# A change to a kernel

A Trainium2 kernel in raw Bass. Each change is traced through the code before it is run; then its result is given, and at the end why.

## The inputs

From the reference program:

~~~python
D_MODEL = 1024
BATCH = 1
SEQ = 1024
DEPTH = 1
CHUNK = 64
GDN_HEADS = 4
GDN_DK = 128
GDN_DV = 128
GDN_CONV = 4
SWA_Q_HEADS = 8
SWA_KV_HEADS = 2
SWA_HEAD_DIM = 64
WINDOW = 128
WIN_CHUNKS = WINDOW // CHUNK
D_MIX = GDN_HEADS * GDN_DV + SWA_Q_HEADS * SWA_HEAD_DIM
GDN_QKV = 2 * GDN_HEADS * GDN_DK + GDN_HEADS * GDN_DV
GDN_Z = GDN_HEADS * GDN_DV
SWA_Q = SWA_Q_HEADS * SWA_HEAD_DIM
SWA_KV = SWA_KV_HEADS * SWA_HEAD_DIM
D_PROJ = GDN_QKV + GDN_Z + 2 * GDN_HEADS + SWA_Q + 2 * SWA_KV
N_GROUPS = 4
EXPERTS_PER_GROUP = 4
N_EXPERTS = N_GROUPS * EXPERTS_PER_GROUP
TOP_K = 2
D_EXPERT = 256
EPS = 1e-6
kernel_name = "hybrid_gdn_swa_sink_hier_moe"
_drawn_inputs = setup_inputs
def setup_inputs(seed: int = 0) -> dict:
    key = jax.random.key(seed)
    ks = jax.random.split(key, 20)
    f32 = jnp.float32
    nrm = lambda k, shape, s: jax.random.normal(k, shape, f32) * s
    dt = jnp.exp(jax.random.uniform(ks[4], (DEPTH, GDN_HEADS), f32, np.log(1e-3), np.log(1e-1)))
    return {
        "x": jax.random.normal(ks[0], (BATCH, SEQ, D_MODEL), f32),
        "attn_norm_g": 1.0 + nrm(ks[1], (DEPTH, D_MODEL), 0.02),
        "w_in": nrm(ks[2], (DEPTH, D_MODEL, D_PROJ), D_MODEL ** -0.5),
        "conv_w": nrm(ks[3], (DEPTH, GDN_CONV, GDN_QKV), GDN_CONV ** -0.5),
        "gdn_a_log": jnp.log(jax.random.uniform(ks[5], (DEPTH, GDN_HEADS), f32, 1.0, 16.0)),
        "gdn_dt_bias": dt + jnp.log(-jnp.expm1(-dt)),
        "gdn_out_norm_g": 1.0 + nrm(ks[6], (DEPTH, GDN_DV), 0.02),
        "swa_q_norm_g": 1.0 + nrm(ks[7], (DEPTH, SWA_HEAD_DIM), 0.02),
        "swa_k_norm_g": 1.0 + nrm(ks[8], (DEPTH, SWA_HEAD_DIM), 0.02),
        "swa_sinks": nrm(ks[9], (DEPTH, SWA_Q_HEADS), 0.5),
        "w_out": nrm(ks[10], (DEPTH, D_MIX, D_MODEL), D_MIX ** -0.5),
        "ffn_norm_g": 1.0 + nrm(ks[11], (DEPTH, D_MODEL), 0.02),
        "w_group": nrm(ks[12], (DEPTH, D_MODEL, N_GROUPS), D_MODEL ** -0.5),
        "b_group": nrm(ks[13], (DEPTH, N_GROUPS), 0.01),
        "w_expert": nrm(ks[14], (DEPTH, D_MODEL, N_EXPERTS), D_MODEL ** -0.5),
        "b_expert": nrm(ks[15], (DEPTH, N_EXPERTS), 0.01),
        "w_gate_up": nrm(ks[16], (DEPTH, N_EXPERTS, D_MODEL, 2 * D_EXPERT), D_MODEL ** -0.5),
        "w_down": nrm(ks[17], (DEPTH, N_EXPERTS, D_EXPERT, D_MODEL), D_EXPERT ** -0.5),
    }
def setup_inputs(seed=0):
    import zlib
    import numpy as np
    out = dict(_drawn_inputs(seed))
    spreads = {}
    factors = {'attn_norm_g': 2.721,
     'gdn_out_norm_g': 13.13,
     'swa_q_norm_g': 8.0,
     'swa_k_norm_g': 8.0,
     'swa_sinks': 8.0,
     'b_group': 64.0,
     'b_expert': 64.0,
     'ffn_norm_g': 8.0}
    for name, (base, spread) in spreads.items():
        noise = np.random.default_rng([zlib.crc32(name.encode()), seed]).standard_normal(out[name].shape)
        drawn = base * np.exp(spread * noise) if base else spread * noise
        out[name] = __import__('jax').numpy.asarray(drawn.astype(out[name].dtype))
    for name, factor in factors.items():
        out[name] = (out[name] * factor).astype(out[name].dtype)
    return out
~~~

## The kernel

This version passes the check below. Parts that the changes do not touch are left out, as marked.

~~~python
from collections import namedtuple
from contextlib import ExitStack
import numpy as np
import concourse.bass as bass
from concourse import mybir
F32 = mybir.dt.float32
I32 = mybir.dt.int32
ALU = mybir.AluOpType
ACT = mybir.ActivationFunctionType
# ... lines 10 to 16 stand in the diff
KD = D // P
H = 4
HP = H * P
DPROJ = 2824
QH, KVH, DH = 8, 2, 64
GRP = QH // KVH
CH = 64
QK = (QH + KVH) * DH
Z0, AL0, BE0, SQ0 = 0, HP, HP + H, HP + 2 * H
SK0 = SQ0 + QH * DH
SV0 = SK0 + KVH * DH
TAIL = SV0 + KVH * DH
CHUNKS = [(0, 512), (512, 512), (1024, 512), (1536, 512), (2048, 512), (2560, 264)]
# ... lines 30 to 33 left out
GROUPS, EPG, NE, DE = 4, 4, 16, 256
NL = GROUPS + NE
TOPK = 2
SLOT_TILES = (TOPK * T - NE) // P + NE
LEVELS = [2, 4, 8, 16, 32, 64]
RSQRT_MAGIC = 0x5F3759DF
NSMALL = 15
VF, VS, VB, VL = 17, 12, 38, 12
BIG = 1e30
def build(nc, x, attn_norm_g, w_in, conv_w, a_log, dt_bias, out_norm_g, q_norm_g, k_norm_g, sinks,
          w_out, ffn_norm_g, w_group, b_group, w_expert, b_expert, w_gate_up, w_down, out, dbg=None):
    with ExitStack() as ctx:
        def sb(name, shape, dt=F32):
# ... lines 47 to 55 stand in the diff
        ones = sb("ones", [P])
        upper = sb("upper", [P])
        upper_strict = sb("upper_strict", [P])
        level_mask = sb("level_mask", [1 + len(LEVELS), P])
        gain1 = sb("gain1", [KD])
        gain2 = sb("gain2", [KD])
        cw = sb("cw", [KW, 3 * H])
        rows = sb("rows", [2 * DH + P + 3 * H + QH + NL])
        GQ, GO, DT, AL, SI, BL = np.cumsum([0, 2 * DH, P, H, H, QH]).tolist()
        gqk = rows[:, GQ:GQ + 2 * DH]
        g_out = rows[:, GO:GO + P]
        dtb = rows[:, DT:DT + H]
        neg_a = rows[:, AL:AL + H]
# ... lines 69 to 72 left out
        xt = sb("xt", [D])
# ... lines 74 to 94 left out
        S = sb("S", [H, P])
# ... lines 96 to 102 left out
        def part(*shape):
            n = int(np.prod(shape))
            a = free[:, taken[0]:taken[0] + n]
            taken[0] += n
            assert taken[0] <= KD * DPROJ
            if len(shape) == 2:
                return a.rearrange("p (a b) -> p a b", a=shape[0])
            if len(shape) == 3:
                return a.rearrange("p (a b c) -> p a b c", a=shape[0], b=shape[1])
            return a
        wgu = [part(KD, 2 * DE) for _ in range(2)]
        wdn = [part(DE // P, D) for _ in range(2)]
        hg = [part(D) for _ in range(2)]
        hgT = [part(KD, P) for _ in range(2)]
        yo = [part(D) for _ in range(2)]
        tnh, glu, gluT = part(DE), part(DE), part(DE // P, P)
        gmax, m1, m2, sump, gate1, gate2, seen = [part(NT) for _ in range(7)]
        og, es, e1, e2 = [part(NT, GROUPS) for _ in range(4)]
        ex = part(NT * GROUPS + NT)
        prod, pick1, pick2, both_picks = [part(NT, GROUPS, EPG) for _ in range(4)]
        run, slot = part(NT + 1, NE), part(NT, NE)
        over = part(NE, NT)
        tiles_of, tiles_to, base = part(NE), part(NE), part(NE)
        slots = part(TOPK * NT)
        slots_i, mod_i, div_i = [part(TOPK * NT).bitcast(I32) for _ in range(3)]
        mod_f, div_f = part(TOPK * NT), part(TOPK * NT)
        iota_i = part(P).bitcast(I32)
        iota_f, tok_f = part(P), part(NT)
        step_f = part(NT)
# ... lines 132 to 143 stand in the diff
        xr = sc[:, :, :].rearrange("p h n -> p (h n)")
        yT, hT2, r, o, o2, kd = pT, pT, vt, X, Y, kn
        pm = [ctx.enter_context(nc.psum_tensor(f"pm{i}", [P, 512], F32)) for i in range(8)]
        def heads(bank, n=P):
            return bank[:, 0:4 * n].rearrange("p (h n) -> p h n", h=4)
        def wide(ap4, n=P):
            return ap4.unsqueeze(2).broadcast_to([P, ap4.shape[1], n])
        L = sems("gain1_loaded consts_loaded ident_made masks_made weights_ready dve_consts x_loaded xr_loaded mid_stored masked")
        w_loaded = [ctx.enter_context(nc.semaphore(f"w_loaded{c}")) for c in range(NC_)]
        wo_loaded = ctx.enter_context(nc.semaphore("wo_loaded"))
        F = sems("ssx_ready h_scaled h_turned hT_ready chunk_done chunk_copied turned ci_copied halo_ready conv_step"
                 " conv_done tanh_ready qkvT_ready sq_ready swa_squared swa_gained qkn_ready u_ready"
                 " exp_ready ln_ready la_ready tz_ready hz_ready gsz_ready front_step scale_step")
        B = sems("kv_turned small_done gi_done kn_ready vt_ready kn_turned knT_ready diff_ready dT_exp dT_ready"
                 " eg_ready kk_done qk_done aT_ready qkT_ready aTm_ready xT0_ready x0_turned x0_copied y_done"
                 " y_copied z_done zt_done x_updated xT_updated ks_done r_ready v0_done v_ready o2_done kd_ready s_done s_updated"
# ... lines 160 to 175 stand in the diff
            with eng.Fori(1, SLOT_TILES // 2 - 1) as u:
                step(2 * u + 1, 1, u)
                step(2 * u + 2, 0, u + 1)
# ... lines 179 to 184 stand in the diff
        def run_tiles(start, front, body, late, eng):
            start(0)
            front(0)
            body(0, 1, None, 2)
            with eng.Fori(1, NT - 2) as i:
                body(i, i + 1, i - 1, i + 2)
            body(NT - 2, NT - 1, NT - 3, None)
            body(NT - 1, None, NT - 2, None)
            late(NT - 1)
        @block.sync
        def _(sp):
            def col(ap1, n):
                return ap1.rearrange("(k p) -> p k", p=P)
# ... lines 198 to 213 left out
            sp.dma_start(xt[:, :], x[0, 0:P, :]).then_inc(L.x_loaded, 16)
            def load_w(c):
                c0, n = CHUNKS[c]
                sp.dma_start(w_sb[:, :, c0:c0 + n],
                             w_in[0, :, c0:c0 + n].rearrange("(k p) n -> p k n", p=P)).then_inc(w_loaded[c], 16)
            sp.dma_start(gain1[:, :], attn_norm_g[0].rearrange("(k p) -> p k", p=P),
                         allow_slow_non_contiguous=True).then_inc(L.gain1_loaded, 16)
            load_w(0)
            for dst, src in small:
                sp.dma_start(dst, src, allow_slow_non_contiguous=True).then_inc(L.consts_loaded, 16)
            def load_rest(t):
                load_w(1)
                load_w(2)
                load_x(1)
                for c in range(3, NC_):
                    load_w(c)
                sp.dma_start(wo_sb[:, :, :], w_out[0].rearrange("(k p) n -> p k n", p=P)).then_inc(wo_loaded, 16)
            def load_x(t):
                if later(t):
                    sp.wait_ge(F.h_turned, t)
# ... lines 234 to 240 stand in the diff
                if nn is not None:
                    load_x(nn)
                if pv is not None:
                    store(pv)
# ... lines 245 to 252 stand in the diff
                    return
                with sp.If(n_used > m):
                    whole()
                with sp.Else():
                    sign()
            def load_w1(m, b):
                e = sp.value_load(texp[0:1, bass.ds(m, 1)], min_val=0, max_val=NE - 1)
                def load(dst, src):
                    if not isinstance(m, int) or m > 1:
                        sp.wait_ge(M.gu_done, m - 1)
                    sp.dma_start(dst, src).then_inc(w1_loaded[b], 16)
                if_used(m, lambda: load(wgu[b], w_gate_up[0, bass.ds(e, 1)].rearrange("o (k p) n -> p (o k) n", p=P)),
                        lambda: load(wgu[b][0:1, 0, :], w_gate_up[0, 0, 0:1, :]))
            def load_w2(m, b):
                e = sp.value_load(texp[0:1, bass.ds(m, 1)], min_val=0, max_val=NE - 1)
                def load(dst, src):
                    if not isinstance(m, int) or m > 1:
                        sp.wait_ge(M.down_done, 2 * m - 2)
# ... lines 271 to 280 stand in the diff
            load_w2(0, 0)
            load_w1(1, 1)
            load_w2(1, 1)
            load_w1(2, 0)
# ... lines 285 to 303 stand in the diff
                return pe.matmul(o_, lhsT=l_, rhs=r_, start=start, stop=stop, skip_group_check=True)
            def turn(o_, in_):
                return pe.transpose(o_, in_, ident[:, :])
            def turn_h(t):
                pe.wait_ge(F.h_scaled, t + 1)
                if not isinstance(t, int) or t:
                    pe.wait_ge(F.chunk_copied, 6 * t)
                for k in range(KD):
                    ins = turn(pm[k // 4][:, (k % 4) * P:(k % 4 + 1) * P], xt[:, k * P:(k + 1) * P])
                ins.then_inc(F.h_turned, 1)
            def project(t, c):
                c0, n = CHUNKS[c]
                if c < 2:
# ... lines 317 to 325 left out
                for k in range(KD):
                    ins = mm(pm[BANK[c]][:, 0:n], hT[:, k, :], w_sb[:, k, c0:c0 + n], k == 0, k == KD - 1)
# ... lines 328 to 354 left out
            def out_half(t, n):
                pe.wait_ge(B.yT_ready, t + 1)
                for k in range(KD):
                    ins = mm(pm[6 + n][:, :], yT[:, k, :], wo_sb[:, k, n * 512:(n + 1) * 512], k == 0, k == KD - 1)
# ... lines 359 to 364 left out
            def logits(t):
                pe.wait_ge(B.hT2_ready, 2 * t + 2)
                for k in range(KD):
                    ins = mm(pm[6][:, 0:NL], hT2[:, k, :], w_rt[:, k, :], k == 0, k == KD - 1)
# ... lines 369 to 375 left out
            def body(t, nx, pv, nn):
                if not later(t):
                    pe.wait_ge(wo_loaded, 16)
                    pe.wait_ge(L.masks_made, 1)
                    pe.wait_ge(L.consts_loaded, 16 * NSMALL)
# ... lines 381 to 399 left out
                for h in range(H):
                    ins = mm(pm[5][:, h * P:(h + 1) * P], la[:, h:h + 1].broadcast_to([P, P]), upper[:, :])
                ins.then_inc(B.gi_done, 1)
                mm(pm[4][:, 8:8 + H], upper[:, :], la)
                mm(pm[4][:, 12:12 + H], ones[:, :], la)
                pe.wait_ge(F.sq_ready, t + 1)
                for h in range(2 * H):
                    ins = mm(pm[4][:, h:h + 1], ctmp[:, h, :], ones[:, 0:1])
# ... lines 408 to 418 left out
                for h in range(H):
                    ins = mm(pm[3][:, h * P:(h + 1) * P], knT[:, h, :], knT[:, h, :])
                ins.then_inc(B.kk_done, 1)
                pe.wait_ge(B.diff_ready, t + 1)
                for h in range(H):
                    ins = mm(pm[5][:, h * P:(h + 1) * P], knT[:, h, :], qkvT[:, h, :])
# ... lines 425 to 434 left out
                for l in range(n):
# ... lines 436 to 440 left out
                    for h in range(H):
                        ins = mm(pm[3][:, h * P:(h + 1) * P], aTm[:, l % 2, h, :], X[:, h, :])
                    ins.then_inc(B.y_done, 1)
                    if l == 0:
                        if later(t):
                            pe.wait_ge(B.s_updated, t)
                        for h in range(H):
                            ins = mm(pm[4][:, h * P:(h + 1) * P], knT[:, h, :], S[:, h, :])
# ... lines 449 to 475 left out
                    if l < n - 1:
                        for h in range(H):
                            ins = mm(pm[2][:, h * P:(h + 1) * P], XT[:, h, :], Y[:, h, :])
                    else:
                        for h in range(H):
                            ins = mm(pm[2][:, h * P:(h + 1) * P], qkvT[:, h, :], S[:, h, :])
# ... lines 482 to 484 left out
                    for h in range(H):
                        ins = mm(pm[5][:, h * P:(h + 1) * P], Y[:, h, :], XT[:, h, :])
                    ins.then_inc(B.zt_done, 1)
                    if l == 2:
                        pe.wait_ge(B.qT_ready, t + 1)
                        pe.wait_ge(B.kWin_ready, t + 1)
                        mm(pm[6][:, 0:P], ident[:, :], ident[:, :])
                        for kv in range(KVH):
                            for half in range(2):
# ... lines 494 to 496 left out
                                for g in range(GRP):
                                    ins = mm(pm[6 + kv][half * CH:(half + 1) * CH, g * P:(g + 1) * P],
# ... lines 499 to 502 left out
                for half in range(2):
                    for h in range(QH):
                        kv, g = h // GRP, h % GRP
                        ins = mm(pm[6 + kv][half * CH:(half + 1) * CH, g * (DH + 1):(g + 1) * (DH + 1)],
# ... lines 507 to 510 left out
                for h in range(H):
                    ins = mm(pm[3][:, h * P:(h + 1) * P], XT[:, h, :], r[:, h, :])
# ... lines 513 to 517 left out
                for h in range(H):
                    ins = mm(pm[5][:, h * P:(h + 1) * P], kd[:, h, :], V[:, h, :])
                ins.then_inc(B.s_done, 1)
                for h in range(H):
                    ins = mm(pm[4][:, h * P:(h + 1) * P], qkT[:, h, :], V[:, h, :])
                ins.then_inc(B.o2_done, 1)
                if nn is not None:
                    project(nn, 0)
            pe.wait_ge(L.ident_made, 1)
            run_tiles(start, front, body, late, pe)
            pe.wait_ge(R.picks, 1)
            picks = both_picks.rearrange("p t g e -> p (t g e)")
            mm(pm[0][:, 0:P], upper_strict[:, :], picks)
# ... lines 531 to 537 stand in the diff
            def if_used(m, products, nothing):
                if isinstance(m, int) and m < NE:
                    products()
                    return
                with pe.If(n_used > m):
                    products()
                with pe.Else():
                    nothing()
            def turn_rows(m, b, u):
                pe.wait_ge(gathered[b], 16 * u + 16)
                if later(m):
                    pe.wait_ge(M.hT_ready, 2 * m)
                for k in range(KD):
                    ins = turn(pm[k // 4][:, (k % 4) * P:(k % 4 + 1) * P], hg[b][:, k * P:(k + 1) * P])
                ins.then_inc(M.turned, 1)
            def gate_up(m, b, u):
                pe.wait_ge(M.hT_ready, 2 * m + 2)
                pe.wait_ge(w1_loaded[b], 16 * u + 16)
                def products():
                    for k in range(KD):
                        ins = mm(pm[2 + b][:, :], hgT[b][:, k, :], wgu[b][:, k, :], k == 0, k == KD - 1)
                    ins.then_inc(M.gu_done, 1)
                def nothing():
                    mm(pm[2 + b][:, 0:4], ident[:, :], ident[:, 0:4]).then_inc(M.gu_done, 1)
                if_used(m, products, nothing)
            def down(m, b, u):
                pe.wait_ge(M.glu_ready, m + 1)
                for k in range(DE // P):
                    ins = turn(pm[4][:, k * P:(k + 1) * P], glu[:, k * P:(k + 1) * P])
                ins.then_inc(M.glu_turned, 1)
                pe.wait_ge(w2_loaded[b], 16 * u + 16)
                if later(m):
                    pe.wait_ge(M.y0_ready, m)
                    pe.wait_ge(M.y1_ready, m)
                pe.wait_ge(M.gluT_ready, m + 1)
                def products():
                    for n in range(2):
                        for k in range(DE // P):
                            ins = mm(pm[6 + n][:, :], gluT[:, k, :], wdn[b][:, k, n * 512:(n + 1) * 512], k == 0,
                                     k == DE // P - 1)
                        ins.then_inc(M.down_done, 1)
                def nothing():
                    for n in range(2):
                        mm(pm[6 + n][:, 0:4], ident[:, :], ident[:, 0:4]).then_inc(M.down_done, 1)
                if_used(m, products, nothing)
            def step(m, b, u):
                if not isinstance(m, int) or m < SLOT_TILES - 1:
                    turn_rows(m + 1, 1 - b, u + b)
                gate_up(m, b, u)
                if later(m):
                    down(m - 1, 1 - b, u - 1 + b)
            turn_rows(0, 0, 0)
            run_slots(pe, step, lambda: down(SLOT_TILES - 1, 0, SLOT_TILES // 2))
        @block.scalar
        def _(act):
            def square_x(t):
                act.wait_ge(L.x_loaded, 16 * t + 16)
                act.activation(pT[:, :, :], xt[:, :].rearrange("p (k n) -> p k n", n=P), ACT.Square,
                               accum_out=fs[:, 0:1]).then_inc(F.ssx_ready, 1)
            def copy_chunk(t, c):
# ... lines 598 to 605 left out
                act.activation(dst, pm[BANK[c]][:, 0:n], ACT.Copy).then_inc(F.chunk_copied, 1)
            def copy_ci(t, j):
# ... lines 608 to 610 left out
                act.activation(ci[:, H * j:H * j + H, HALO:HALO + P], heads(pm[TURN_BANK[j]]), ACT.Copy).then_inc(F.ci_copied, 1)
            def gates(t):
# ... lines 613 to 616 left out
                act.activation(fs[:, 24:24 + H], tail[:, BE0:BE0 + H], ACT.Tanh, scale=0.5)
                if later(t):
                    act.wait_ge(B.ya_ready, t)
                act.activation(gsz[:, :, :], tail[:, Z0:Z0 + HP].rearrange("p (h n) -> p h n", h=H), ACT.Tanh,
                               scale=0.5).then_inc(F.tz_ready, 1)
# ... lines 622 to 633 left out
            def front(t):
                act.wait_ge(L.consts_loaded, 16 * NSMALL)
                act.activation(neg_a, neg_a, ACT.Exp).then_inc(L.weights_ready, 1)
                for c in range(3):
                    copy_chunk(t, c)
                act.wait_ge(L.masks_made, 1)
# ... lines 640 to 648 left out
            def copy_yT(t):
                act.wait_ge(B.y_turned, t + 1)
                act.activation(yT[:, 0:4, :], heads(pm[6]), ACT.Copy)
                act.activation(yT[:, 4:8, :], heads(pm[7]), ACT.Copy).then_inc(B.yT_ready, 1)
            def square_xm(t):
                act.wait_ge(B.xm_ready, 2 * t + 2)
                act.activation(y_mix[:, :], xr, ACT.Square, accum_out=bs[:, 88:89]).then_inc(B.ss2_ready, 1)
# ... lines 656 to 658 left out
            def body(t, nx, pv, nn):
# ... lines 660 to 667 left out
                act.activation(vt[:, :, :], heads(pm[3]), ACT.Copy).then_inc(B.vt_ready, 1)
# ... lines 669 to 672 left out
                act.activation(knT[:, :, :], heads(pm[2]), ACT.Copy).then_inc(B.knT_ready, 1)
# ... lines 674 to 677 left out
                act.activation(X[:, :, :], heads(pm[2]), ACT.Copy).then_inc(B.x0_copied, 1)
                for l in range(len(LEVELS)):
                    act.wait_ge(B.y_done, 6 * t + l + 1)
                    act.activation(Y[:, :, :], heads(pm[3]), ACT.Copy).then_inc(B.y_copied, 1)
# ... lines 682 to 684 left out
                    if l == 2:
                        act.wait_ge(B.swa_turned, t + 1)
                        act.activation(qT[:, :, :], heads(pm[6]), ACT.Copy).then_inc(B.qT_ready, 1)
                        act.wait_ge(B.kOld_ready, t + 1)
                        act.activation(kWin[:, 0:3:2, :], pm[7][:, 0:P].rearrange("p (a b) -> p a b", a=2),
                                       ACT.Copy).then_inc(B.kWin_ready, 1)
# ... lines 691 to 696 left out
                    if l == 4:
                        act.wait_ge(B.sc_ready, t + 1)
                        act.activation(sc[:, :, :], sc[:, :, :], ACT.Exp, scale=DH ** -0.5).then_inc(B.p_ready, 1)
                        act.activation(bs[:, 56:64], bs[:, 48:56], ACT.Exp, scale=DH ** -0.5).then_inc(B.sink_exp, 1)
                        ahead(4)
                act.wait_ge(B.p_turned, t + 1)
                act.activation(pT[:, 0:4, :], heads(pm[6]), ACT.Copy)
                act.activation(pT[:, 4:8, :], heads(pm[7]), ACT.Copy).then_inc(B.pT_ready, 1)
                ahead(5)
                if nx is not None:
                    swa_squares(nx)
                    silu(nx)
                    gates(nx)
                    squares(nx)
# ... lines 711 to 716 stand in the diff
                    act.wait_ge(M.glu_ready, m)
                act.activation(tnh, pm[2 + b][:, 0:DE], ACT.Tanh, scale=0.5).then_inc(M.tanh_ready, 1)
                if later(m):
                    copy_out(m - 1, 1 - b, u - 1 + b)
            def copy_out(m, b, u):
# ... lines 722 to 728 stand in the diff
            def stepper(sem, t, per):
                count = [0]
                def step(ins):
                    count[0] += 1
                    ins.then_inc(sem, 1)
                    v.wait_ge(sem, per * t + count[0])
                return step, count
            def rsqrt(step, y, a, tmp, src, scale):
                step(v.tensor_scalar(a, src, scale, EPS, ALU.mult, ALU.add))
                step(v.tensor_scalar(y.bitcast(I32), a.bitcast(I32), 1, None, ALU.logical_shift_right))
                step(v.tensor_scalar(y.bitcast(I32), y.bitcast(I32), -1, RSQRT_MAGIC, ALU.mult, ALU.add))
                for _i in range(3):
                    step(v.tensor_tensor(tmp, y, y, ALU.mult))
                    step(v.scalar_tensor_tensor(tmp, tmp, -0.5, a, ALU.mult, ALU.mult))
                    step(v.scalar_tensor_tensor(y, tmp, 1.5, y, ALU.add, ALU.mult))
            class Front:
# ... lines 745 to 748 left out
                def scale_x(self):
                    v.wait_ge(F.ssx_ready, self.t + 1)
                    rsqrt(self.scale_step, fs[:, 1:2], fs[:, 2:3], fs[:, 3:4], fs[:, 0:1], 1.0 / D)
                    v.tensor_scalar(xt[:, :], xt[:, :], fs[:, 1:2], None, ALU.mult).then_inc(F.h_scaled, 1)
                    assert self.scale_count[0] == VS, self.scale_count
                def copy_hT(self):
                    v.wait_ge(F.h_turned, self.t + 1)
                    if not later(self.t):
                        v.wait_ge(L.gain1_loaded, 16)
# ... lines 758 to 760 left out
                def gate_inputs(self):
                    v.wait_ge(F.chunk_copied, 6 * self.t + 5)
                    self.step(v.tensor_tensor(fs[:, 4:8], tail[:, AL0:AL0 + H], dtb, ALU.add))
                    self.step(v.tensor_scalar(fs[:, 12:16], fs[:, 4:8], 0.0, None, ALU.max))
                    v.scalar_tensor_tensor(fs[:, 8:12], fs[:, 12:16], -2.0, fs[:, 4:8], ALU.mult,
                                           ALU.add).then_inc(F.u_ready, 1)
                def gate_outputs(self):
                    v.wait_ge(F.ln_ready, self.t + 1)
                    self.step(v.tensor_scalar(fs[:, 4:8], fs[:, 4:8], 0.0, None, ALU.max))
                    self.step(v.tensor_tensor(fs[:, 16:20], fs[:, 16:20], fs[:, 4:8], ALU.add))
                    v.wait_ge(F.tz_ready, self.t + 1)
                    v.tensor_tensor(fs[:, 20:24], fs[:, 16:20], neg_a, ALU.mult)
                    v.tensor_scalar(fs[:, 28:32], fs[:, 24:28], 0.5, 0.5, ALU.mult, ALU.add).then_inc(F.la_ready, 1)
                    v.wait_ge(F.hz_ready, self.t + 1)
                    v.scalar_tensor_tensor(gsz[:, :, :], gsz[:, :, :], 1.0,
                                           tail[:, Z0:Z0 + HP].rearrange("p (h n) -> p h n", h=H),
                                           ALU.add, ALU.mult).then_inc(F.gsz_ready, 1)
                def attention_norm(self):
                    v.wait_ge(F.swa_squared, self.t + 1)
                    self.step(v.tensor_reduce(fs[:, 32:42], qkg[:, :, :], AX_X, ALU.add))
# ... lines 781 to 788 left out
                def silu(self):
                    v.wait_ge(F.tanh_ready, self.t + 1)
                    v.scalar_tensor_tensor(qkvT[:, :, :], ctmp[:, :, :], 1.0, cv[:, :, :], ALU.add,
# ... lines 792 to 796 left out
            def front(t):
                v.wait_ge(L.consts_loaded, 16 * NSMALL)
                v.wait_ge(L.weights_ready, 1)
# ... lines 800 to 802 left out
                v.tensor_scalar(cw[:, :, :], cw[:, :, :], 0.5, None, ALU.mult).then_inc(L.dve_consts, 1)
                v.wait_ge(L.dve_consts, 1)
                v.wait_ge(L.masks_made, 1)
# ... lines 806 to 814 left out
            class Late:
# ... lines 816 to 818 left out
                def add_x(self, n):
                    if n == 0:
                        v.wait_ge(L.xr_loaded, 16 * self.t + 16)
                    v.wait_ge(B.out_done, 2 * self.t + n + 1)
                    v.tensor_tensor(xr[:, 512 * n:512 * n + 512], xr[:, 512 * n:512 * n + 512], pm[6 + n][:, :],
                                    ALU.add).then_inc(B.xm_ready, 1)
                def norm(self):
                    v.wait_ge(B.ss2_ready, self.t + 1)
                    rsqrt(self.step, bs[:, 89:90], bs[:, 90:91], bs[:, 91:92], bs[:, 88:89], 1.0 / D)
                    v.tensor_scalar(y_mix[:, :], xr, bs[:, 89:90], None, ALU.mult).then_inc(B.hm_ready, 1)
# ... lines 829 to 834 left out
                def copy_logits(self):
                    v.wait_ge(B.logits_done, self.t + 1)
                    v.tensor_tensor(lg[:, bass.ds(self.t, 1), :], pm[6][:, 0:NL].unsqueeze(1), b_rt.unsqueeze(1),
                                    ALU.add).then_inc(B.lg_ready, 1)
# ... lines 839 to 845 left out
            def body(t, nx_, pv_, nn_):
# ... lines 847 to 888 left out
                for l in range(len(LEVELS)):
# ... lines 890 to 908 left out
                    if l == 2:
                        v.wait_ge(B.scores_done, t + 1)
                        if later(t):
                            v.wait_ge(L.mid_stored, 32 * t)
                        top = bs[:, 64:72]
                        for kv in range(KVH):
                            src = heads(pm[6 + kv])
                            if not later(t):
                                v.tensor_tensor(sc[:, 4 * kv:4 * kv + 4, :], src,
                                                key_mask[:, None, :].broadcast_to([P, GRP, P]),
                                                ALU.add).then_inc(L.masked, 1)
                                v.wait_ge(L.masked, kv + 1)
# ... lines 921 to 938 left out
                for kv in range(KVH):
                    ins = v.tensor_tensor(bs[:, 96 + 4 * kv:100 + 4 * kv], pv_out[kv][:, :, DH],
                                          bs[:, 56 + 4 * kv:60 + 4 * kv], ALU.add)
# ... lines 942 to 949 left out
                v.tensor_tensor(S[:, :, :], S[:, :, :], heads(pm[5]), ALU.add).then_inc(B.s_updated, 1)
                v.wait_ge(B.o2_done, t + 1)
                step(v.tensor_tensor(o[:, :, :], o[:, :, :], heads(pm[4]), ALU.add))
# ... lines 953 to 956 left out
                step(v.tensor_reduce(bs[:, 72:76], o2[:, :, :], AX_X, ALU.add))
# ... lines 958 to 970 left out
            v.wait_ge(R.iotas, 1)
            step, count = stepper(R.route_step, 0, 0)
# ... lines 973 to 984 left out
            tt(og, gl, over_last(gmax, GROUPS), ALU.is_equal)
            first_only(og)
            tt(prod, el, over_last(og, EPG), ALU.mult)
            step(v.tensor_reduce(es, prod.rearrange("p t g e -> p t e g"), AX_X, ALU.add))
            step(v.tensor_reduce(m1, es, AX_X, ALU.max))
            tt(e1, es, over_last(m1, EPG), ALU.is_equal)
            first_only(e1)
            step(v.scalar_tensor_tensor(es, e1, -BIG, es, ALU.mult, ALU.add))
            step(v.tensor_reduce(m2, es, AX_X, ALU.max))
            tt(e2, es, over_last(m2, EPG), ALU.is_equal)
            first_only(e2)
            v.tensor_tensor(ex[:, NT * GROUPS:], m2, m1, ALU.subtract).then_inc(R.exp_in, 1)
            for pick, e in ((pick1, e1), (pick2, e2)):
                tt(pick, over_last(og, EPG), e.unsqueeze(2).broadcast_to([P, NT, GROUPS, EPG]), ALU.mult)
            v.tensor_tensor(both_picks, pick1, pick2, ALU.add).then_inc(R.picks, 1)
            v.wait_ge(R.exp_out, 1)
            step(v.tensor_reduce(sump, ex[:, 0:NT * GROUPS].rearrange("p (t g) -> p t g", g=GROUPS), AX_X, ALU.add))
            step(v.scalar_tensor_tensor(sump, ex[:, NT * GROUPS:], 1.0, sump, ALU.add, ALU.mult))
            step(v.reciprocal(gate1, sump))
            tt(gate2, gate1, ex[:, NT * GROUPS:], ALU.mult)
            v.wait_ge(R.counts, 1)
            step(v.memset(run[:, 0, :], 0.0))
            tot = pm[0][:, P:2 * P].rearrange("p (t e) -> p t e", e=NE)
            for t in range(NT):
                tt(run[:, t + 1, :], tot[:, t, :], run[:, t, :], ALU.add)
            tt(slot, pm[0][:, 0:P].rearrange("p (t e) -> p t e", e=NE), run[:, 0:NT, :], ALU.add)
            tt(over, over_last(run[:, NT, :], NT), step_f.unsqueeze(1).broadcast_to([P, NE, NT]), ALU.is_gt)
            step(v.tensor_reduce(tiles_of, over, AX_X, ALU.add))
            step(v.tensor_tensor_scan(tiles_to, ones[:, 0:NE], tiles_of, 0.0, ALU.mult, ALU.add))
            tt(base, tiles_to, tiles_of, ALU.subtract)
            step(v.scalar_tensor_tensor(slot, base.unsqueeze(1).broadcast_to([P, NT, NE]), float(P), slot,
                                        ALU.mult, ALU.add))
            for c, pick in enumerate((pick1, pick2)):
                tt(prod, pick, slot.rearrange("p t (g e) -> p t g e", g=GROUPS), ALU.mult)
                step(v.tensor_reduce(slots[:, c * NT:(c + 1) * NT], prod.rearrange("p t g e -> p t (g e)"), AX_X, ALU.add))
            tt(past[0:1], tiles_to[0:1].unsqueeze(1).broadcast_to([1, SLOT_TILES + 1, NE]),
               over_last(iota_f[0:1, 0:SLOT_TILES + 1], NE), ALU.is_le)
            step(v.tensor_reduce(texp_f[0:1], past[0:1], AX_X, ALU.add))
            step(v.tensor_scalar(texp_f[0:1], texp_f[0:1], float(NE - 1), None, ALU.min))
            step(v.tensor_copy(texp[0:1], texp_f[0:1]))
            step(v.tensor_copy(used[0:1], tiles_to[0:1, NE - 1:NE]))
            step(v.tensor_copy(slots_i, slots))
            step(v.tensor_scalar(mod_i, slots_i, P - 1, None, ALU.bitwise_and))
            step(v.tensor_scalar(div_i, slots_i, P.bit_length() - 1, None, ALU.logical_shift_right))
            step(v.tensor_copy(mod_f, mod_i))
# ... lines 1030 to 1039 stand in the diff
                    if n == 0 and (not isinstance(m, int) or m > 1):
                        v.wait_ge(M.gu_done, m - 1)
                    v.tensor_tensor(hgT[b][:, 4 * n:4 * n + 4, :], heads(pm[n]), wide(gain2[:, 4 * n:4 * n + 4]),
                                    ALU.mult).then_inc(M.hT_ready, 1)
            def swiglu(m, b, u):
                v.wait_ge(M.tanh_ready, m + 1)
                if later(m):
                    v.wait_ge(M.glu_turned, m)
                v.scalar_tensor_tensor(tnh, tnh, 1.0, pm[2 + b][:, 0:DE], ALU.add, ALU.mult).then_inc(M.glu_step, 1)
                v.wait_ge(M.glu_step, m + 1)
                v.scalar_tensor_tensor(glu, tnh, 0.5, pm[2 + b][:, DE:2 * DE], ALU.mult, ALU.mult).then_inc(M.glu_ready, 1)
            def copy_out(m, b, u):
                v.wait_ge(M.glu_turned, m + 1)
                v.tensor_copy(gluT, pm[4][:, 0:DE].rearrange("p (k n) -> p k n", n=P)).then_inc(M.gluT_ready, 1)
# ... lines 1054 to 1060 stand in the diff
                if later(m):
                    copy_out(m - 1, 1 - b, u - 1 + b)
# ... lines 1063 to 1078 stand in the diff
            count = [0]
            def step(ins):
                count[0] += 1
                ins.then_inc(made, 1)
                g.wait_ge(made, count[0])
            def select(m, pattern, base, cm, op=ALU.is_ge, fill=0.0):
                step(g.affine_select(out=m, in_=m, pattern=pattern, compare_op=op, fill=fill, base=base,
                                     channel_multiplier=cm))
            step(g.memset(ones[:, :], 1.0))
            step(g.memset(ident[:, :], 0.0))
            g.affine_select(out=ident[:, :], in_=ident[:, :], pattern=[[-1, P]], compare_op=ALU.not_equal, fill=1.0,
                            base=0, channel_multiplier=1).then_inc(L.ident_made, 1)
            step(g.memset(upper[:, :], 1.0))
# ... lines 1092 to 1107 left out
            g.memset(ci[:, :, :], 0.0).then_inc(L.masks_made, 1)
            g.wait_ge(L.masks_made, 1)
            g.wait_ge(L.dve_consts, 1)
# ... lines 1111 to 1118 left out
            def conv(t):
# ... lines 1120 to 1123 left out
                for j in range(1, KW):
                    g.tensor_tensor(ctmp[:, :, :], ci[:, :, j:j + P], wide(cw[:, j, :]), ALU.mult).then_inc(F.conv_step, 1)
                    g.wait_ge(F.conv_step, (2 * KW - 3) * t + 2 * j - 1)
                    ins = g.tensor_tensor(cv, cv, ctmp[:, :, :], ALU.add)
# ... lines 1128 to 1156 left out
                copy(vWin[0:CH, 0, :, 0:DH], vin[0:CH]).then_inc(B.vWin_ready, 1)
                g.wait_ge(B.kn_ready, t + 1)
                g.wait_ge(B.eg_ready, t + 1)
                g.wait_ge(B.kn_turned, t + 1)
                g.tensor_tensor(kd[:, :, :], kn[:, :, :], wide(bs[:, 4:8]), ALU.mult).then_inc(B.kd_ready, 1)
                if nx is not None:
                    halo(nx)
                    conv(nx)
                    front_tail(nx)
            run_tiles(lambda t: None, front, body, lambda t: None, g)
            g.wait_ge(B.lg_ready, NT)
            step(g.iota(iota_i, [[1, P]], base=0, channel_multiplier=0))
            step(g.tensor_copy(iota_f, iota_i))
# ... lines 1170 to 1193 stand in the diff
def kernel(**inputs):
    import concourse.bacc as bacc
    from concourse.bass_utils import run_bass_kernel_spmd
    nc = bacc.Bacc("TRN2", target_bir_lowering=False, num_devices=1)
    arrays, args = {}, []
    for name in _INS:
# ... lines 1200 to 1205 stand in the diff
~~~

## The check

Each version is built for the chip and then run in the instruction-level simulator with its race detector on. The run must end, and the outputs must be finite and agree with the reference within bounds. A version can fail by a data race, a semaphore race, a deadlock, NaN or inf, wrong values, a read of memory that it has not written, or a refusal by the build. The simulator fills memory that was never written with NaN and refuses most reads of bytes that still belong to an earlier tile. The race detector takes semaphore waits and drains, with what follows from them, as order. Queue order serves between TensorE's matmuls and transposes, except in the row-tile case below; on another engine it does not order a compute instruction's write after an earlier compute instruction's read, whatever the distance. It also counts as data races, when nothing orders them, two engines on one PSUM bank and 32-partition quadrant, reads included; two matmuls from different row tiles of one tiling mode into one bank and quadrant; and two Pool instructions in which different Q7 cores both read or both write the same 16 partitions, the cores being counted from each operand's start partition. A wait on an engine's compute instruction covers its earlier compute instructions. Most reads of SBUF or PSUM bytes last written under another tensor's name are refused, padding included.

## Change 1, to the kernel above

~~~diff
--- before.py
+++ after.py
@@ -10,7 +10,6 @@
 AX_X = mybir.AxisListType.X
 P = 128
 EPS = 1e-6
-OUT_BUFS = 4
 D = 1024
 T = 1024
 NT = T // P
@@ -47,9 +46,7 @@
             return ctx.enter_context(nc.sbuf_tensor(name, [P] + shape, dt))
         def sems(names, about=""):
             return namedtuple("Signals", names)(*[ctx.enter_context(nc.semaphore(about + n)) for n in names.split()])
-        x_mid = nc.dram_tensor("x_mid", [T, D], F32).ap()
         h_mid = nc.dram_tensor("h_mid", [T, D], F32).ap()
-        y_slots = nc.dram_tensor("y_slots", [SLOT_TILES * P, D], F32).ap()
         w_sb = sb("w_sb", [KD, DPROJ])
         wo_sb = sb("wo_sb", [KD, D])
         ident = sb("ident", [P])
@@ -132,12 +129,10 @@
         past = part(SLOT_TILES + 1, NE)
         texp_f, texp = part(SLOT_TILES + 1), part(SLOT_TILES + 1).bitcast(I32)
         used = part(1).bitcast(I32)
-        idx = part(SLOT_TILES + 1).bitcast(I32)
+        idx, idx_out = [part(SLOT_TILES + 1).bitcast(I32) for _ in range(2)]
+        slot_gate, spill, spill_row = part(SLOT_TILES + 1), part(SLOT_TILES + 1), part(1)
         hot_mod = [hgT[u // 8].rearrange("p k n -> p (k n)")[:, (u % 8) * P:(u % 8 + 1) * P] for u in range(TOPK * NT)]
-        hot_div = yo[0][:, 0:TOPK * NT * 32].rearrange("p (u m) -> p u m", m=32)
-        out_a, out_b = [[wgu[b][:, 2 * i:2 * i + 2, :].rearrange("p k n -> p (k n)") for i in range(OUT_BUFS)]
-                        for b in range(2)]
-        x_all = wo_sb
+        hot_div = yo[0][:, 0:TOPK * NT * 64].rearrange("p (u c m) -> p u c m", c=2, m=32)
         y_mix = sb("y_mix", [D])
         sc = sb("sc", [QH, P])
         pT = sb("pT", [QH, P])
@@ -160,16 +155,12 @@
                  " o_ready ya_ready swa_turned qT_ready kWin_ready kOld_ready vOld_ready vWin_ready scores_done"
                  " top_found sc_ready p_ready p_turned pT_ready pv_done sink_in sink_exp yb_ready y_turned yT_ready out_done"
                  " xm_ready ss2_ready hm_ready hm_turned hT2_ready logits_done lg_ready back_step late_step")
-        R = sems("iotas route_step exp_in exp_out picks counts hots idx_summed idx_ready ready", "route_")
+        R = sems("iotas route_step exp_in exp_out picks counts hots idx_summed idx_gather idx_ready ready", "route_")
         M = sems("turned hT_ready gu_done tanh_ready glu_step glu_ready glu_turned gluT_ready down_done"
-                 " y0_ready y1_ready half_summed summed", "slots_")
+                 " y0_ready y1_ready", "slots_")
         gathered, w1_loaded, w2_loaded, y_stored = [
             [ctx.enter_context(nc.semaphore(f"{n}{b}")) for b in range(2)]
             for n in "gathered w1_loaded w2_loaded y_stored".split()]
-        a_loaded, b_loaded = [[ctx.enter_context(nc.semaphore(f"{n}{b}")) for b in range(OUT_BUFS)]
-                              for n in ("a_loaded", "b_loaded")]
-        x_all_loaded = ctx.enter_context(nc.semaphore("x_all_loaded"))
-        out_stored = ctx.enter_context(nc.semaphore("out_stored"))
         def run_slots(eng, step, last):
             for m in range(3):
                 step(m, m % 2, m // 2)
@@ -179,6 +170,8 @@
             step(SLOT_TILES - 2, 1, SLOT_TILES // 2 - 1)
             step(SLOT_TILES - 1, 0, SLOT_TILES // 2)
             last()
+        def gate_of(m):
+            return slot_gate[:, bass.ds(m, 1)]
         block = ctx.enter_context(nc.Block())
         def later(t):
             return not isinstance(t, int) or t > 0
@@ -234,7 +227,7 @@
                     sp.dma_start(xt[:, :], x[0, bass.ts(t, P), :]).then_inc(L.x_loaded, 16)
             def store(t):
                 sp.wait_ge(B.xm_ready, 2 * t + 2)
-                sp.dma_start(x_mid[bass.ts(t, P), :], xr).then_inc(L.mid_stored, 16)
+                sp.dma_start(out[bass.ts(t, P), :], xr).then_inc(L.mid_stored, 16)
                 sp.wait_ge(B.hm_ready, t + 1)
                 sp.dma_start(h_mid[bass.ts(t, P), :], y_mix[:, :]).then_inc(L.mid_stored, 16)
             def body(t, nx, pv, nn):
@@ -245,8 +238,6 @@
                 sp.wait_ge(B.p_turned, t + 1)
                 sp.dma_start(xr, x[0, bass.ts(t, P), :]).then_inc(L.xr_loaded, 16)
             run_tiles(lambda t: None, load_rest, body, store, sp)
-            sp.wait_ge(L.mid_stored, 32 * NT)
-            sp.dma_start(x_all[:, :, :], x_mid.rearrange("(t p) d -> p t d", p=P)).then_inc(x_all_loaded, 16)
             def if_used(m, whole, sign):
                 if isinstance(m, int) and m < NE:
                     whole()
@@ -271,10 +262,6 @@
                     sp.dma_start(dst, src).then_inc(w2_loaded[b], 16)
                 if_used(m, lambda: load(wdn[b], w_down[0, bass.ds(e, 1)].rearrange("o (k p) n -> p (o k) n", p=P)),
                         lambda: load(wdn[b][0:1, 0, :], w_down[0, 0, 0:1, :]))
-            def store_y(m, b):
-                sp.wait_ge(M.y0_ready, m + 1)
-                sp.wait_ge(M.y1_ready, m + 1)
-                sp.dma_start(y_slots[bass.ts(m, P), :], yo[b]).then_inc(y_stored[b], 16)
             sp.wait_ge(R.ready, 1)
             n_used = sp.value_load(used[0:1, 0:1], min_val=0, max_val=SLOT_TILES)
             load_w1(0, 0)
@@ -285,19 +272,9 @@
             with sp.Fori(0, SLOT_TILES // 2 - 1) as u:
                 load_w1(2 * u + 3, 1)
                 load_w2(2 * u + 2, 0)
-                store_y(2 * u, 0)
                 load_w1(2 * u + 4, 0)
                 load_w2(2 * u + 3, 1)
-                store_y(2 * u + 1, 1)
             load_w2(SLOT_TILES - 1, 0)
-            for m in range(SLOT_TILES - 3, SLOT_TILES):
-                store_y(m, m % 2)
-            for b in range(2):
-                sp.wait_ge(y_stored[b], 16 * ((SLOT_TILES + 1 - b) // 2))
-            for t in range(NT):
-                sp.wait_ge(M.summed, t + 1)
-                sp.dma_start(out[0, t * P:(t + 1) * P, :], x_all[:, t, :]).then_inc(out_stored, 16)
-            sp.wait_ge(out_stored, 16 * NT)
         @block.tensor
         def _(pe):
             def mm(o_, l_, r_, start=True, stop=True):
@@ -531,7 +508,7 @@
             mm(pm[0][:, P:2 * P], ones[:, :], picks).then_inc(R.counts, 1)
             for u in range(TOPK * NT):
                 pe.wait_ge(R.hots, u + 1)
-                ins = mm(pm[1][:, 0:32], hot_mod[u], hot_div[:, u, :], u == 0, u == TOPK * NT - 1)
+                ins = mm(pm[1][:, 0:64], hot_mod[u], hot_div[:, u, :, :], u == 0, u == TOPK * NT - 1)
             ins.then_inc(R.idx_summed, 1)
             pe.wait_ge(R.ready, 1)
             n_used = pe.value_load(used[0:1, 0:1], min_val=0, max_val=SLOT_TILES)
@@ -711,6 +688,7 @@
             run_tiles(square_x, front, body, late, act)
             act.wait_ge(R.exp_in, 1)
             act.activation(ex, ex, ACT.Exp).then_inc(R.exp_out, 1)
+            act.wait_ge(R.idx_ready, 1)
             def step(m, b, u):
                 act.wait_ge(M.gu_done, m + 1)
                 if later(m):
@@ -722,7 +700,7 @@
                 act.wait_ge(M.down_done, 2 * m + 2)
                 if not isinstance(u, int) or u > 0:
                     act.wait_ge(y_stored[b], 16 * u)
-                act.activation(yo[b][:, 512:], pm[7][:, :], ACT.Copy).then_inc(M.y1_ready, 1)
+                act.activation(yo[b][:, 512:], pm[7][:, :], ACT.Copy, scale=gate_of(m)).then_inc(M.y1_ready, 1)
             run_slots(act, step, lambda: copy_out(SLOT_TILES - 1, 0, SLOT_TILES // 2))
         @block.vector
         def _(v):
@@ -1030,10 +1008,17 @@
             v.tensor_copy(div_f, div_i).then_inc(R.ready, 1)
             v.wait_ge(R.ready, 1)
             for u in range(TOPK * NT):
-                v.tensor_scalar(hot_mod[u], iota_f, mod_f[:, u:u + 1], tok_f[:, u % NT:u % NT + 1], ALU.is_equal, ALU.mult)
-                v.tensor_scalar(hot_div[:, u, :], iota_f[:, 0:32], div_f[:, u:u + 1], None, ALU.is_equal).then_inc(R.hots, 1)
+                gate = (gate1, gate2)[u // NT][:, u % NT:u % NT + 1]
+                v.tensor_scalar(hot_mod[u], iota_f, mod_f[:, u:u + 1], None, ALU.is_equal)
+                v.tensor_scalar(hot_div[:, u, 0, :], iota_f[:, 0:32], div_f[:, u:u + 1], tok_f[:, u % NT:u % NT + 1],
+                                ALU.is_equal, ALU.mult)
+                v.tensor_scalar(hot_div[:, u, 1, :], iota_f[:, 0:32], div_f[:, u:u + 1], gate,
+                                ALU.is_equal, ALU.mult).then_inc(R.hots, 1)
             v.wait_ge(R.idx_summed, 1)
-            v.tensor_copy(idx, pm[1][:, 0:32]).then_inc(R.idx_ready, 1)
+            v.tensor_copy(idx, pm[1][:, 0:32]).then_inc(R.idx_gather, 1)
+            step(v.tensor_copy(slot_gate, pm[1][:, 32:64]))
+            step(v.tensor_scalar(spill, slot_gate, 0.0, spill_row, ALU.is_equal, ALU.mult))
+            v.tensor_tensor(idx_out, spill, pm[1][:, 0:32], ALU.max).then_inc(R.idx_ready, 1)
             def copy_rows(m, b, u):
                 v.wait_ge(M.turned, m + 1)
                 for n in range(2):
@@ -1054,7 +1039,7 @@
                 v.wait_ge(M.down_done, 2 * m + 1)
                 if not isinstance(u, int) or u > 0:
                     v.wait_ge(y_stored[b], 16 * u)
-                v.tensor_copy(yo[b][:, 0:512], pm[6][:, :]).then_inc(M.y0_ready, 1)
+                v.tensor_scalar(yo[b][:, 0:512], pm[6][:, :], gate_of(m), None, ALU.mult).then_inc(M.y0_ready, 1)
             def step_m(m, b, u):
                 if not isinstance(m, int) or m < SLOT_TILES - 1:
                     copy_rows(m + 1, 1 - b, u + b)
@@ -1063,16 +1048,6 @@
                 swiglu(m, b, u)
             copy_rows(0, 0, 0)
             run_slots(v, step_m, lambda: copy_out(SLOT_TILES - 1, 0, SLOT_TILES // 2))
-            v.wait_ge(x_all_loaded, 16)
-            for t in range(NT):
-                i, k = t % OUT_BUFS, 16 * (t // OUT_BUFS) + 16
-                v.wait_ge(a_loaded[i], k)
-                v.scalar_tensor_tensor(x_all[:, t, :], out_a[i], gate1[:, t:t + 1], x_all[:, t, :], ALU.mult,
-                                       ALU.add).then_inc(M.half_summed, 1)
-                v.wait_ge(M.half_summed, t + 1)
-                v.wait_ge(b_loaded[i], k)
-                v.scalar_tensor_tensor(x_all[:, t, :], out_b[i], gate2[:, t:t + 1], x_all[:, t, :], ALU.mult,
-                                       ALU.add).then_inc(M.summed, 1)
         @block.gpsimd
         def _(g):
             made = ctx.enter_context(nc.semaphore("pool_made"))
@@ -1170,24 +1145,33 @@
             step(g.iota(iota_i[:, 0:NT], [[P, NT]], base=0, channel_multiplier=0))
             step(g.tensor_copy(step_f, iota_i[:, 0:NT]))
             step(g.iota(iota_i[:, 0:NT], [[P, NT]], base=0, channel_multiplier=1))
-            g.tensor_copy(tok_f, iota_i[:, 0:NT]).then_inc(R.iotas, 1)
-            g.wait_ge(L.mid_stored, 32 * NT)
-            g.wait_ge(R.idx_ready, 1)
-            for m in range(SLOT_TILES):
+            step(g.tensor_copy(tok_f, iota_i[:, 0:NT]))
+            step(g.iota(iota_i[:, 0:1], [[0, 1]], base=T, channel_multiplier=1))
+            g.tensor_copy(spill_row, iota_i[:, 0:1]).then_inc(R.iotas, 1)
+            def gather(m):
                 if m > 1:
                     g.wait_ge(M.turned, m - 1)
                 g.indirect_dma_start(hg[m % 2], None, h_mid,
                                      bass.IndirectOffsetOnAxis(idx[:, m:m + 1], 0)).then_inc(gathered[m % 2], 16)
+            def scatter(m):
+                g.wait_ge(M.y0_ready, m + 1)
+                g.wait_ge(M.y1_ready, m + 1)
+                if m:
+                    g.wait_ge(y_stored[(m - 1) % 2], 16 * ((m - 1) // 2 + 1))
+                g.indirect_dma_start(out, bass.IndirectOffsetOnAxis(idx_out[:, m:m + 1], 0), yo[m % 2], None,
+                                     compute_op=ALU.add).then_inc(y_stored[m % 2], 16)
+            g.wait_ge(L.mid_stored, 32 * NT)
+            g.wait_ge(R.idx_gather, 1)
+            gather(0)
+            gather(1)
+            gather(2)
+            g.wait_ge(R.idx_ready, 1)
+            for m in range(SLOT_TILES):
+                if m + 3 < SLOT_TILES:
+                    gather(m + 3)
+                scatter(m)
             for b in range(2):
                 g.wait_ge(y_stored[b], 16 * ((SLOT_TILES + 1 - b) // 2))
-            for t in range(NT):
-                i = t % OUT_BUFS
-                if t >= OUT_BUFS:
-                    g.wait_ge(M.summed, t - OUT_BUFS + 1)
-                g.indirect_dma_start(out_a[i], None, y_slots,
-                                     bass.IndirectOffsetOnAxis(slots_i[:, t:t + 1], 0)).then_inc(a_loaded[i], 16)
-                g.indirect_dma_start(out_b[i], None, y_slots,
-                                     bass.IndirectOffsetOnAxis(slots_i[:, NT + t:NT + t + 1], 0)).then_inc(b_loaded[i], 16)
 _INS = ["x", "attn_norm_g", "w_in", "conv_w", "gdn_a_log", "gdn_dt_bias", "gdn_out_norm_g", "swa_q_norm_g",
         "swa_k_norm_g", "swa_sinks", "w_out", "ffn_norm_g", "w_group", "b_group", "w_expert", "b_expert",
         "w_gate_up", "w_down"]
@@ -1200,6 +1184,6 @@
         a = np.ascontiguousarray(inputs[name])
         arrays[f"in_{name}"] = a
         args.append(nc.dram_tensor(f"in_{name}", a.shape, mybir.dt.from_np(a.dtype), kind="ExternalInput").ap())
-    out = nc.dram_tensor("out", [1, T, D], F32, kind="ExternalOutput").ap()
+    out = nc.dram_tensor("out", [T + P, D], F32, kind="ExternalOutput").ap()
     build(nc, *args, out)
-    return run_bass_kernel_spmd(nc, [arrays], core_ids=[0]).results[0]["out"]
+    return run_bass_kernel_spmd(nc, [arrays], core_ids=[0]).results[0]["out"][:T].reshape(1, T, D)
~~~

### Trace

1. The hunks in order.
 - `OUT_BUFS`, `x_mid`, `y_slots`, `out_a/out_b` and `x_all` go.
 - New `idx_out`, `slot_gate`, `spill`, `spill_row`; `hot_div` grows to `TOPK * NT * 64` columns of `yo[0]`.
 - Semaphores: `idx_gather` is added; `half_summed`, `summed`, `a_loaded`, `b_loaded`, `x_all_loaded`, `out_stored` go.
 - `gate_of(m)` slices `slot_gate`.
 - SP stores the residual to `out`, and drops `store_y` and the final stores.
 - PE sums 64 columns of `pm[1]` instead of 32.
 - ACT waits `R.idx_ready` and scales `yo[:, 512:]` by the gate.
 - DVE builds three one-hot pieces, then `idx`, `slot_gate`, `spill`, `idx_out`, and scales `yo[:, 0:512]`; its final sum goes.
 - Pool makes `spill_row`, gathers after `idx_gather`, and scatters with add into `out`.
 - `out` becomes `[T + P, D]`, cut to `[:T]` on return.

2. Sizes. SLOT_TILES = (2048 - 16)//128 + 16 = 31, so the new columns are 32, 32, 32 and 1 words. `hot_div` takes 16*64 = 1024 columns, exactly `yo[0]`. The PSUM product is 64 fp32 columns inside one bank, with `u == 0` starting the group. The space fits, since `part` asserts its own bound and the growth is small.

3. Is `spill_row` written before its read? Pool does `g.iota(iota_i[:, 0:1], [[0, 1]], base=T, ...)` after a stepped copy of `tok_f`, then `g.tensor_copy(spill_row, iota_i[:, 0:1]).then_inc(R.iotas, 1)`. That iota carries `step`, so it has completed before the copy. DVE begins routing with `v.wait_ge(R.iotas, 1)`, which also covers `tok_f`. Closed.

4. Are the index and gate values right? For a filled slot, column div of the product gives tok in 0:32 and the gate in 32:64, one nonzero term each. `spill` is (gate == 0) * (T + p), zero here, and the max gives tok. An empty slot gives tok 0, gate 0, and T + p, so indices run up to 1151 in a tensor of 1152 rows. A tile belongs to one expert, and a token's two experts differ, so rows within one scatter are unique; spill rows differ by partition. A gate that underflowed to 0 would contribute 0 anyway. The values hold.

5. Operand legality. `v.tensor_tensor(idx_out, spill, pm[1][:, 0:32], ALU.max)` has a single PSUM input and an SBUF output. Two pointer scalars in `hot_div[:, u, 0, :]` are both fp32, so they share one dtype, as the Trainium skill's Vector pages require. The accumulating indirect DMA is issued from Pool, the place for it. No objection.

6. `hot_mod`/`hot_div` against later writers of `hgT` and `yo[0]`. DVE waits `R.idx_summed` before it writes `hgT` in `copy_rows`. ACT writes `yo[0]` after `M.down_done`, a PE signal later than the 16 products. Ordered.

7. Who else touches `pm[1]` while DVE unpacks it? The DVE lines are:
 `v.tensor_copy(idx, pm[1][:, 0:32]).then_inc(R.idx_gather, 1)`
 `step(v.tensor_copy(slot_gate, pm[1][:, 32:64]))`
 then `spill`, then `v.tensor_tensor(idx_out, spill, pm[1][:, 0:32], ALU.max).then_inc(R.idx_ready, 1)`.
 So two reads of `pm[1]` come after the `idx_gather` increment. Before the change the single read carried `idx_ready`, and Pool gathered only after that.
 Pool now does `g.wait_ge(R.idx_gather, 1)`, `gather(0)`, which raises `gathered[0]` to 16.
 PE runs `turn_rows(0, 0, 0)`: `pe.wait_ge(gathered[b], 16 * u + 16)`, that is gathered[0] >= 16. `later(0)` is false, so the `M.hT_ready` wait is skipped. Then `turn(pm[k // 4]...)` for k = 4..7 writes `pm[1]` columns 0:512, all partitions.

8. Does another wait order those reads before the transposes? PE's earlier waits in the routing are `R.picks`, `R.hots` up to 16 and `R.ready`, all signalled by DVE before `idx_summed`. After the products its only new wait is `gathered[0]`, whose chain back to DVE ends at the `idx` copy. `R.idx_ready` is waited on by ACT and by Pool after `gather(2)`; gather(0) precedes that wait. DVE's `copy_rows(0)` waits for `M.turned` after its own reads, which orders DVE after PE for later work, not PE after these reads. Nothing orders the `slot_gate` copy or the `idx_out` max against PE's writes to bank 1, on the same quadrants and the same columns. In time the gather costs around 2 µs, so the bytes would often survive, yet between two engines the detector counts only semaphore waits and drains, with what follows from them. The PSUM page of the Trainium skill says semaphore-guard by bank × quadrant, and here the guard is missing.

9. Pool's new pipeline. gather(2) needs turned >= 1. At m = 0, gather(3) needs turned >= 2, and PE's step 0 turns tile 1 with no scatter needed. At m = 15, gather(18) needs turned >= 17, reached in PE's step 16 after down(14), whose `y` copies need scatter 12 at most. The last gather is m + 3 = 30. No cycle appears.

10. Scatter order. Scatter m waits y0/y1 at m + 1, and the previous scatter's full count on the other semaphore: m = 1 waits y_stored[0] >= 16; m = 30 waits y_stored[1] >= 240. Totals are 16*16 and 16*15, matching the final waits. `L.mid_stored` at 32*NT puts all residual stores before the first add. Each accumulate is alone in flight.

11. Spill rows 1024..1151 of `out` are accumulated into, and no printed line writes them first. Whether the simulator treats an external output as filled with NaN or as zero is not shown, and they are cut off on return. This is a second, uncertain exposure, of a never-written read, met at the first scatter with empty slots.

12. Weighing. The unordered `pm[1]` reads stand on every schedule by semaphore order and are met at tile 0, before any scatter. The spill rows come later and are less sure. The forecast is a data race between the DVE reads of `pm[1]` for `slot_gate` and `idx_out` and the PE transposes of `turn_rows(0, 0, 0)`.

Verdict before the run: it fails with a data race (chance of passing: 8 in 100).

### Result

The version failed with a data race.

~~~text
PsumBankConflict: PSUM bank conflict (core 0): PE WRITE(pm1) and the earlier DVE READ(pm1) both use PSUM bank 1, partitions 0-31, and nothing orders them: the earlier instruction is DVE instruction #1198 and engine PE is only synchronized with DVE instructions through #1195.
Prior Instruction I-4096 : DVE TensorTensor wait:S[route_route_step]>=67 out=[dt.int32@w_sb_set+21361:[[22592, 128], [1, 32]]] in=[dt.float32@w_sb_set+21425:[[22592, 128], [1, 32]], dt.float32@pm1_set:[[512, 128], [1, 32]]] op=AluOpType.max  update:S[route_idx_ready]++1
Current Instruction I-1896 :  PE Matmult out=[dt.float32@pm1_set:[[512, 128], [1, 128]]] in=[dt.float32@ident_set:[[128, 128], [1, 128]], dt.float32@w_sb_set+12800:[[22592, 128], [1, 128]]] start_tensor_calc=True stop_tensor_calc=True is_transpose=True tile_size=(128, 128) tile_position=(0, 0) 
~~~

## Trying a fix

Steps 7 and 8 found this fault. DVE instruction #1198, the `ALU.max` that reads `pm1` and raises `route_idx_ready`, is unordered with the PE transpose; PE knows DVE only through #1195, by the count the `idx` copy. PE must wait for `R.idx_ready` before `turn_rows(0, 0, 0)`, so the early gathers can stay.

~~~diff
--- before.py
+++ after.py
@@ -564,4 +564,5 @@
                 if later(m):
                     down(m - 1, 1 - b, u - 1 + b)
+            pe.wait_ge(R.idx_ready, 1)
             turn_rows(0, 0, 0)
             run_slots(pe, step, lambda: down(SLOT_TILES - 1, 0, SLOT_TILES // 2))
~~~

`R.idx_ready` rides on the last DVE read of `pm[1]` and covers the `slot_gate` copy before it, so every transpose follows both reads. No cycle arises: DVE reaches that increment after `R.idx_summed`, and Pool's `gather(2)` needs only `M.turned` of tile 0, which PE then supplies. The risk left is the scatter with add into rows 1024 to 1151 of `out`, which no printed line writes; a refusal there would have been hidden until now. Chance of passing: 77 in 100.

The patched version passed the check.

The run confirms that one PE wait on `R.idx_ready` orders the transposes after every read of `pm[1]`; the patched version was not run on a chip. The patch cures the fault and leaves `gather(0)` and `gather(1)` free to run before `R.idx_ready`. Of the three early gathers only these two stay early: `gather(2)` waits for `M.turned` of tile 0, which PE now raises only after `R.idx_ready`. It gives up the overlap of tile 0's transposes with the `slot_gate`, `spill` and `idx_out` instructions, also for k = 0 to 3, which write `pm[0]`. A wait just before k = 4 would keep that part, but no run tested it.

## Why change 1 failed

The rule is the check's: two engines on one PSUM bank and quadrant need an order, reads included. Before the change, `idx_ready` sat on the only read of the index columns, and the gathers waited for it, so `gathered[0]` carried that order on to PE.

The PSUM page says that the chip neither stalls nor arbitrates collisions. However, the DMA page puts the fixed cost near 2 µs, so the short DVE reads would likely finish first. Harm on a chip is possible but unproven.

The trace in hindsight. Steps 7 and 8 decided it. Step 9 is false in "reached in PE's step 16 after down(14)". `gather(18)` needs turned >= 17, which `turn_rows(16)` gives at the start of step 15, after `down(13)` and before `down(14)`; the finding of no cycle stands. Step 11's doubt about rows 1024 to 1151 is settled for the simulator: the patched version keeps the same scatter and `spill_row` lines and passes.

To carry over. When a change moves a signal to the first of several accesses to a PSUM bank, check that whatever the signal releases, through a DMA here, does not lead to another engine reading or writing that bank in the same 32-partition quadrant with no order to the remaining accesses.
